# A change to a kernel

A Trainium2 kernel in raw Bass. Each change is traced through the code before it is run; then its result is given, and at the end why.

## The inputs

From the reference program:

~~~python
D_MODEL = 1024
BATCH = 1
SEQ = 256
DEPTH = 2
ATTN_WIDTH = D_MODEL // 2
HEAD_DIM = 64
N_ATTN_HEADS = ATTN_WIDTH // HEAD_DIM
DILATED_PATTERNS = ((128, 1), (512, 4), (2048, 16))
REL_BUCKETS = 32
REL_MAX_DISTANCE = 1024
SSM_WIDTH = D_MODEL - ATTN_WIDTH
SSM_GROUP = 16
SSM_GROUPS = SSM_WIDTH // SSM_GROUP
SSM_STATE = 64
STEP_MIN = 1e-3
STEP_MAX = 1e-1
PEER_HEADS = 8
PEER_KEYS = 128
PEER_EXPERTS = PEER_KEYS * PEER_KEYS
PEER_QUERY_DIM = 128
PEER_TOPK = 16
PEER_CHUNK = 128
EPS = 1e-6
NEG_INF = -1e30
kernel_name = "hybrid_dilated_attn_s5_peer_encoder"
_drawn_inputs = setup_inputs
def setup_inputs(seed: int = 0) -> dict:
    key = jax.random.key(seed)
    ks = jax.random.split(key, 24)
    f32 = jnp.float32
    def nrm(k, shape, scale):
        return jax.random.normal(k, shape, f32) * scale
    mix_in = 3 * ATTN_WIDTH + SSM_WIDTH
    ssm_shape = (DEPTH, 2, SSM_GROUPS, SSM_STATE)
    return {
        "x": nrm(ks[0], (BATCH, SEQ, D_MODEL), 1.0),
        "w_in": nrm(ks[1], (DEPTH, D_MODEL, mix_in), D_MODEL ** -0.5),
        "w_out": nrm(ks[2], (DEPTH, D_MODEL, D_MODEL), D_MODEL ** -0.5),
        "rel_bias": nrm(ks[3], (REL_BUCKETS, N_ATTN_HEADS), 0.5),
        "g_attn": 1.0 + nrm(ks[4], (DEPTH, ATTN_WIDTH), 0.05),
        "g_ssm": 1.0 + nrm(ks[5], (DEPTH, SSM_WIDTH), 0.05),
        "norm_mix": 1.0 + nrm(ks[6], (DEPTH, D_MODEL), 0.05),
        "norm_ffn": 1.0 + nrm(ks[7], (DEPTH, D_MODEL), 0.05),
        "lam_re": -0.5 + nrm(ks[8], ssm_shape, 0.01),
        "lam_im": math.pi * jnp.arange(SSM_STATE, dtype=f32) + nrm(ks[9], ssm_shape, 0.01),
        "log_step": jax.random.uniform(ks[10], (DEPTH, 2, SSM_GROUPS), f32,
                                       minval=math.log(STEP_MIN), maxval=math.log(STEP_MAX)),
        "b_re": nrm(ks[11], (DEPTH, 2, SSM_GROUPS, SSM_STATE, SSM_GROUP), (2 * SSM_GROUP) ** -0.5),
        "b_im": nrm(ks[12], (DEPTH, 2, SSM_GROUPS, SSM_STATE, SSM_GROUP), (2 * SSM_GROUP) ** -0.5),
        "c_re": nrm(ks[13], (DEPTH, 2, SSM_GROUPS, SSM_GROUP, SSM_STATE), (2 * SSM_STATE) ** -0.5),
        "c_im": nrm(ks[14], (DEPTH, 2, SSM_GROUPS, SSM_GROUP, SSM_STATE), (2 * SSM_STATE) ** -0.5),
        "d_skip": nrm(ks[15], (DEPTH, SSM_WIDTH), 1.0),
        "w_glu": nrm(ks[16], (DEPTH, SSM_WIDTH, 2 * SSM_WIDTH), SSM_WIDTH ** -0.5),
        "w_query": nrm(ks[17], (DEPTH, D_MODEL, PEER_HEADS * PEER_QUERY_DIM), D_MODEL ** -0.5),
        "sub_keys": nrm(ks[18], (DEPTH, 2, PEER_HEADS, PEER_KEYS, PEER_QUERY_DIM // 2),
                         (PEER_QUERY_DIM // 2) ** -0.5),
        "expert_u": nrm(ks[19], (DEPTH, PEER_EXPERTS, D_MODEL), D_MODEL ** -0.5),
        "expert_v": nrm(ks[20], (DEPTH, PEER_EXPERTS, D_MODEL), PEER_HEADS ** -0.5),
        "norm_final": 1.0 + nrm(ks[21], (D_MODEL,), 0.05),
    }
def setup_inputs(seed=0):
    import zlib
    import numpy as np
    out = dict(_drawn_inputs(seed))
    spreads = {}
    factors = {}
    for name, (base, spread) in spreads.items():
        noise = np.random.default_rng([zlib.crc32(name.encode()), seed]).standard_normal(out[name].shape)
        drawn = base * np.exp(spread * noise) if base else spread * noise
        out[name] = __import__('jax').numpy.asarray(drawn.astype(out[name].dtype))
    for name, factor in factors.items():
        out[name] = (out[name] * factor).astype(out[name].dtype)
    return out
~~~

## The kernel

This version passes the check below. Parts that the changes do not touch are left out, as marked.

~~~python
import concourse.bass as bass
from concourse import mybir
from contextlib import ExitStack
F32 = mybir.dt.float32
F32R = mybir.dt.float32r
U32 = mybir.dt.uint32
ALU = mybir.AluOpType
ACT = mybir.ActivationFunctionType
AX = mybir.AxisListType
P = 128
D = 1024
S = 256
DEPTH = 2
AW = 512
# ... lines 15 to 17 left out
DC = D // P
TT = S // P
NT = 8
PH = 8
PK = 128
TOPK = 16
# ... lines 24 to 28 left out
INV_TWO_PI = 0.15915494309189535
TWO_PI_BELOW = 6.28318501
HALF_PI = 1.5707963267948966
# ... lines 32 to 37 stand in the diff
    with ctx:
        def sb(name, shape, dt=F32):
            return ctx.enter_context(nc.sbuf_tensor(name, shape, dt))
        def sem(name):
            return ctx.enter_context(nc.semaphore(name))
        cst = sb("cst", [P, NCONST])
        ident, antiident, iota = cst[:, 0:P], cst[:, P:2 * P], cst[:, 2 * P:3 * P]
        steps_ab = cst[:, 3 * P:3 * P + 32]
        iota16 = cst[:, 2 * P:2 * P + TOPK]
        gain = sb("gain", [P, 28])
        g_mix, g_ffn, g_cat, d_skip = gain[:, 0:8], gain[:, 8:16], gain[:, 16:24], gain[:, 24:28]
        tiny = sb("tiny", [P, 4])
# ... lines 50 to 56 stand in the diff
        w_hl = [sb(f"w_hl{i}", [P, 2, S], F32R) for i in range(2)]
# ... lines 58 to 63 stand in the diff
        def take(words):
            at[0] += words
            assert at[0] <= PK * S
            return arena[:, at[0] - words:at[0]]
        xs_f = take(TT * D)
        xs = xs_f.rearrange("p (a n) -> p a n", a=TT)
# ... lines 70 to 82 stand in the diff
        tab = take(2 * NT * S).rearrange("p (s n t) -> p s n t", s=2, n=NT)
        turn_f = take(2 * 2 * S)
        turn = turn_f.rearrange("p (s r t) -> p s r t", s=2, r=2)
        turn2 = take(2 * 2 * S).rearrange("p (s r t) -> p s r t", s=2, r=2)
        drive = take(2 * 2 * S).rearrange("p (s r t) -> p s r t", s=2, r=2)
        state = take(2 * 2 * S).rearrange("p (s r t) -> p s r t", s=2, r=2)
        outc = take(2 * 2 * S).rearrange("p (s r t) -> p s r t", s=2, r=2)
        outs = take(2 * 2 * S).rearrange("p (s r t) -> p s r t", s=2, r=2)
        w_out_sb = arena[:, big:big + DC * D].rearrange("p (k n) -> p k n", k=DC)
        xn = arena[:, big:big + TT * D].rearrange("p (a n) -> p a n", a=TT)
        b_f = take(NT * 2 * P)
        b_sb = b_f.rearrange("p (n r m) -> p n r m", n=NT, r=2)
        mixT = b_f.rearrange("p (k t) -> p k t", k=DC)
        c_raw = take(NT * 2 * 32).rearrange("p (n r m) -> p n r m", n=NT, r=2)
        c_sb = take(3 * NT * 32).rearrange("p (j n m) -> p j n m", j=3, n=NT)
        probs_f = take(4 * S)
        probs = probs_f.rearrange("p (s t) -> p s t", s=4)
# ... lines 100 to 106 stand in the diff
        par = take(3 * 32).rearrange("p (k n) -> p k n", k=3)
        sm = take(24 * 32).rearrange("p (k n) -> p k n", k=24)
        stat = take(32)
        sel0 = at[0]
        wq_slot = bias_f[:, 0:2048].rearrange("p (s k n) -> p s k n", s=2, k=DC)
        key_slot = bias_f[:, 2048:2048 + 2 * P].rearrange("p (s n) -> p s n", s=2)
        at[0] = big
        def again(words):
            return take(words)
        qh = again(S)
# ... lines 117 to 128 left out
        sel = again(3 * TT * PH * TOPK).rearrange("p (k a h j) -> p k a h j", k=3, a=TT, h=PH)
# ... lines 130 to 136 left out
        ps = ctx.enter_context(nc.psum_tensor("ps", [P, 8, 512], F32))
# ... lines 138 to 150 left out
        s_layer = sem("s_layer")
# ... lines 152 to 155 left out
        s_hT = sem("s_hT")
# ... lines 157 to 162 left out
        s_proj = sem("s_proj")
# ... lines 164 to 167 left out
        s_c = sem("s_c")
        s_bu = sem("s_bu")
        s_pp = sem("s_pp")
        s_drive = sem("s_drive")
        s_state = sem("s_state")
        s_outs = sem("s_outs")
        s_outc = sem("s_outc")
        s_y = sem("s_y")
        s_ysum = sem("s_ysum")
        s_yT = sem("s_yT")
# ... lines 178 to 180 left out
        s_ptr = sem("s_ptr")
        s_pT = sem("s_pT")
        s_pv = sem("s_pv")
        s_attn = sem("s_attn")
# ... lines 185 to 194 left out
        s_spill = sem("s_spill")
        s_wq = [sem(f"s_wq{i}") for i in range(2)]
        s_q = sem("s_q")
        s_qh = sem("s_qh")
        s_sc = sem("s_sc")
        s_sc_sb = sem("s_sc_sb")
        s_sc_used = sem("s_sc_used")
        s_topd = sem("s_topd")
        s_gexp = sem("s_gexp")
        s_sel = sem("s_sel")
        s_seltr = sem("s_seltr")
        s_selT = sem("s_selT")
        s_hhi = sem("s_hhi")
# ... lines 208 to 214 stand in the diff
        s_u_hi = sem("s_u_hi")
        s_v_hi = sem("s_v_hi")
        s_u_lo = sem("s_u_lo")
        s_v_lo = sem("s_v_lo")
        s_u_mm = sem("s_u_mm")
        s_v_mm = sem("s_v_mm")
        s_gelu = sem("s_gelu")
        s_wt = sem("s_wt")
# ... lines 223 to 227 left out
        def col(ap, i, n=1):
            return ap[:, bass.ds(i, n)]
# ... lines 230 to 232 left out
        def _(sp):
# ... lines 234 to 242 left out
            def load_u(l, c, s):
                sp.dma_start(u_raw[s][:, :, :], expert_u[bass.ds(l * PK + c, 1), :, :]
                             .rearrange("o p n -> (o p) n").rearrange("p (k n) -> p k n", k=DC)).then_inc(s_u_ld[s], 16)
            def load_v(l, c, s):
                sp.dma_start(v_raw[s][:, :], expert_v[bass.ds(l * PK + c, 1), :, :]
                             .rearrange("o p n -> (o p) n")).then_inc(s_v_ld[s], 16)
            with sp.Fori(0, DEPTH) as l:
                sp.wait_ge(s_layer, 1 + l)
                sp.dma_start(gain[:, :], gains[bass.ds(l, 1), :, :].rearrange("o p n -> (o p) n"))\
                    .then_inc(s_gain, 16)
                sp.dma_start(par, ssm_par[bass.ds(l, 1), :, :, :].rearrange("o p k n -> (o p) k n"))\
                    .then_inc(s_par, 16)
# ... lines 255 to 261 stand in the diff
                    sp.dma_start(w_slot_f, w_in[bass.ds(it, 1), :, :].rearrange("o p n -> (o p) n"))\
                        .then_inc(s_w, 16)
                    sp.wait_ge(s_bu, 1 + it * NT)
                    sp.dma_start(b_f, ssm_b[bass.ds(it, 1), :, :].rearrange("o p n -> (o p) n"))\
                        .then_inc(s_bc, 16)
                    sp.wait_ge(s_c, 1 + it)
                    sp.dma_start(c_raw, ssm_c[bass.ds(it, 1), :, :].rearrange("o p n -> (o p) n")
                                 .rearrange("p (n r m) -> p n r m", n=NT, r=2)).then_inc(s_bc, 16)
                sp.wait_ge(s_proj, 1 + (l + 1) * 3 * NQ)
                sp.dma_start(w_glu_sb, w_glu[bass.ds(l, 1), :, :].rearrange("o p n -> (o p) n")
                             .rearrange("p (k n) -> p k n", k=4)).then_inc(s_wglu, 16)
                sp.wait_ge(s_y, 1 + (l + 1) * NT * NQ)
                sp.dma_start(w_out_sb, w_out[bass.ds(l, 1), :, :].rearrange("o p n -> (o p) n")
# ... lines 275 to 297 stand in the diff
            sp.dma_start(gfin, norm_final.partition_broadcast(P)).then_inc(s_gfin, 16)
            sp.wait_ge(s_fin, 1)
            sp.dma_start(out.rearrange("(a p) n -> p a n", p=P), xn).then_inc(s_out, 16)
            sp.wait_ge(s_out, 16)
        @block.tensor
        def _(pe):
# ... lines 304 to 313 left out
            with pe.Fori(0, DEPTH) as l:
# ... lines 315 to 317 left out
                with pe.Fori(0, NQ) as q:
                    it = l * NQ + q
                    pe.wait_ge(s_hT, (2 * l + 1) * DC)
                    pe.wait_ge(s_bias, 16 * (l + 1))
                    pe.wait_ge(s_w, 16 * (it + 1))
                    pe.wait_ge(s_attn, 1 + it)
                    pe.wait_ge(s_pT, 1 + it * 2)
                    for kind, bank, o in ((3, 4, 0), (0, 0, 0), (1, 0, S)):
# ... lines 326 to 328 left out
                        if kind != 0:
                            m.then_inc(s_proj, 1)
# ... lines 331 to 334 left out
                    m.then_inc(s_proj, 1)
                    def b_product(n):
                        if n < 2:
                            pe.wait_ge(s_pp, 1 + it * NT)
                        else:
                            pe.wait_ge(s_pp, 1 + it * NT + n - 1)
# ... lines 341 to 343 left out
                        m.then_inc(s_bu, 1)
                    def c_product(n):
                        pe.wait_ge(s_outc, 1 + it * NT + n + 1)
# ... lines 347 to 353 left out
                        m.then_inc(s_y, 1)
# ... lines 355 to 362 left out
                    def prob_transposes(head):
# ... lines 364 to 369 left out
                        m.then_inc(s_ptr, 1)
                    def values(head):
                        pe.wait_ge(s_pT, 1 + it * 2 + head + 1)
# ... lines 373 to 385 left out
                    pe.wait_ge(s_ysum, 1 + it)
                    pe.wait_ge(s_c, 1 + it + 1)
# ... lines 388 to 398 left out
                pe.wait_ge(s_yT, 1 + NQ * (l + 1))
                pe.wait_ge(s_attn, 1 + NQ * (l + 1))
# ... lines 401 to 409 left out
                pe.wait_ge(s_mixT, (l + 1) * DC)
                pe.wait_ge(s_wout, 16 * (l + 1))
                for a in range(TT):
                    for half in range(2):
                        for k in range(DC):
                            m = pe.matmul(ps[:, 4 + 2 * a + half, :], mixT[:, k, a * P:(a + 1) * P],
                                          w_out_sb[:, k, half * 512:(half + 1) * 512],
                                          start=(k == 0), stop=(k == DC - 1))
# ... lines 418 to 460 stand in the diff
                            m = pe.matmul(ps[:, 4 + s, 0:S], u_hl[s][:, wp, k, :], h_hl[:, hp_, k, :],
                                          start=(k == 0 and j == 0), stop=(k == DC - 1 and j == 2))
                    m.then_inc(s_u_mm, 1)
                def down(c, s, first=False, last=False):
                    n = l * PK + c
                    pe.wait_ge(s_v_lo, n + 1)
                    pe.wait_ge(s_wt, n + 1)
                    terms = ((0, 0), (0, 1), (1, 0))
                    for a in range(TT):
                        for j, (wp, vp) in enumerate(terms):
                            for half in range(2):
                                m = pe.matmul(ps[:, 2 * a + half, :], w_hl[s][:, wp, a * P:(a + 1) * P],
# ... lines 473 to 488 stand in the diff
            def fenced():
                act.activation(fence[0:1, 0:1], fence[0:1, 1:2], ACT.Copy)
            act.wait_ge(s_toep_mm, 1)
            act.activation(toep_sb, ps[0:NH, 0, :], ACT.Copy).then_inc(s_toep_sb, 1)
# ... lines 493 to 495 left out
            with act.Fori(0, DEPTH) as l:
                act.wait_ge(s_xin, 16)
                act.wait_ge(s_layer, 1 + l)
# ... lines 499 to 514 left out
                for c in range(DC):
                    act.wait_ge(s_tr, l * DC + c // 2 + 1)
                    act.activation(hT[:, c, :], ps[:, c // 2, (c % 2) * S:(c % 2 + 1) * S], ACT.Copy,
                                   scale=g_mix[:, c:c + 1]).then_inc(s_hT, 1)
                with act.Fori(0, NQ) as q:
# ... lines 520 to 526 left out
                    act.wait_ge(s_proj, 1 + it * 3 + 1)
                    act.wait_ge(s_ysum, 1 + it)
                    act.activation(uT, ps[:, 4, 0:S], ACT.Copy).then_inc(s_u_sb, 1)
                    act.activation(uTr, ps[:, 4, 0:S][:, ::-1], ACT.Copy).then_inc(s_u_sb, 1)
                    act.wait_ge(s_proj, 1 + it * 3 + 2)
                    act.activation(qT, ps[:, 0, 0:S], ACT.Copy, scale=HD ** -0.5).then_inc(s_qkv_sb, 1)
                    act.activation(kT, ps[:, 0, S:2 * S], ACT.Copy).then_inc(s_qkv_sb, 1)
                    act.wait_ge(s_proj, 1 + it * 3 + 3)
# ... lines 535 to 543 left out
                    for head in range(2):
                        act.wait_ge(s_ptr, 1 + it * 2 + head + 1)
                        act.activation(pT, ps[:, 4, :].rearrange("p (s a n) -> p s a n", s=2, a=TT), ACT.Copy)\
                            .then_inc(s_pT, 1)
                    act.drain()
                    act.wait_ge(s_ysum, 1 + it + 1)
                    fenced()
                    act.activation(yT[:, bass.ds(q, 1), :].rearrange("p o n -> p (o n)"), ysum[:, 1, :],
                                   ACT.Gelu).then_inc(s_yT, 1)
# ... lines 553 to 555 left out
                act.wait_ge(s_attn, 1 + NQ * (l + 1))
# ... lines 557 to 565 left out
                for c in range(DC):
                    act.wait_ge(s_mixtr, l * (DC // 2) + c // 2 + 1)
# ... lines 568 to 576 left out
                for c in range(DC):
                    act.wait_ge(s_tr, l * DC + DC // 2 + c // 2 + 1)
                    act.activation(hT[:, c, :], ps[:, c // 2, (c % 2) * S:(c % 2 + 1) * S], ACT.Copy,
# ... lines 580 to 635 stand in the diff
                if a:
                    act.drain()
                squares(xs[:, a, :], D, a, turn_f)
            act.drain()
            act.activation(stat[:, 2:4], stat[:, 0:2], ACT.Sqrt, bias=eps_c, scale=1.0 / D).then_inc(s_rms, 1)
        @block.vector
        def _(dve):
            dve.memset(rel_sb, 1.0).then_inc(s_relones, 1)
# ... lines 644 to 652 stand in the diff
            with dve.Fori(0, DEPTH) as l:
                dve.wait_ge(s_rms, 3 * l + 1)
                dve.reciprocal(stat[:, 4:6], stat[:, 2:4])
# ... lines 656 to 723 left out
                with dve.Fori(0, NQ) as q:
# ... lines 725 to 728 left out
                    dve.wait_ge(s_outc, 1 + it * NT)
                    dve.wait_ge(s_tr, l * DC + DC // 2)
# ... lines 731 to 734 left out
                    tt(tab[:, 0, :, :], tab[:, 0, :, :], tab[:, 1, :, :], ALU.subtract).then_inc(s_turns, 1)
# ... lines 736 to 738 left out
                    def turn_in(n):
                        s = n % 2
                        dve.wait_ge(s_bu, 1 + it * NT + n + 1)
                        if n < 2:
                            dve.wait_ge(s_drive, 1 + it * NT)
                        else:
                            dve.wait_ge(s_drive, 1 + it * NT + n - 1)
                        src = ps[:, 5 + s, :].rearrange("p (r t) -> p r t", r=2)
                        tt(turn[:, s, :, :], src, two(1, n), ALU.mult)
                        tt(turn2[:, s, :, :], src, two(0, n), ALU.mult).then_inc(s_pp, 1)
                    def scan(n):
                        s = n % 2
                        dve.wait_ge(s_drive, 1 + it * NT + n + 1)
                        if n < 2:
                            dve.wait_ge(s_y, 1 + it * NT)
                        else:
                            dve.wait_ge(s_y, 1 + it * NT + n - 1)
                        r_all = col(mag, q * NT + n).broadcast_to([P, S])
                        for r in range(2):
                            dve.tensor_tensor_scan(state[:, s, r, :], r_all, drive[:, s, r, :], 0.0,
                                                   ALU.mult, ALU.add).then_inc(s_state, 1)
                        dve.wait_ge(s_state, 1 + 2 * (it * NT + n + 1))
# ... lines 761 to 766 left out
                    def attn_out():
# ... lines 768 to 774 left out
                        m.then_inc(s_attn, 1)
# ... lines 776 to 784 left out
                    dve.wait_ge(s_y, 1 + (it + 1) * NT)
                    dve.scalar_tensor_tensor(ysum[:, 0, :], uT, col(d_skip, q), ps[:, 7, 0:S], ALU.mult, ALU.add)
                    dve.drain()
                    dve.wait_ge(s_yT, 1 + it)
                    tt(ysum[:, 1, :], ysum[:, 0, :], ps[:, 7, S:2 * S][:, ::-1], ALU.add).then_inc(s_ysum, 1)
# ... lines 790 to 799 left out
                for a in range(TT):
                    for half in range(2):
                        dve.wait_ge(s_wo, 4 * l + 2 * a + half + 1)
# ... lines 803 to 812 left out
                tt(h_hl[:, 1, :, :], hT, h_hl[:, 0, :, :].bitcast(F32), ALU.subtract).then_inc(s_hlo, 1)
# ... lines 814 to 824 left out
                    for a, b, v, i in zip(src, spare, vals, idx):
                        m = dve.max_index(i[:, 8:16], v[:, 8:16], b)
                    return m
                with dve.Fori(0, PH) as h:
                    ih = l * PH + h
                    dve.wait_ge(s_sc_sb, 1 + ih + 1)
                    dve.memset(fence[:, 0:1], 0.0)
                    pairs = [(b, a) for b in range(2) for a in range(TT)]
                    top16([sc[:, b, a, :] for b, a in pairs], [sc2[:, b, a, :] for b, a in pairs],
                          [t16[:, b, a, :] for b, a in pairs], [i16u[:, b, a, :] for b, a in pairs])\
                        .then_inc(s_sc_used, 1)
                    dve.drain()
# ... lines 837 to 851 left out
                    for b in range(2):
                        for a in range(TT):
                            tt(pick[:, b, a, :, :], rank[:, b, a, :].unsqueeze(2).broadcast_to([P, 16, 16]),
                               over(iota16, 16), ALU.is_equal)
# ... lines 856 to 859 left out
                    dve.drain()
                    for b in range(2):
                        dve.tensor_reduce(sel[:, b, :, bass.ds(h, 1), :].rearrange("p a o j -> p a (o j)"),
                                          pick[:, b, :, :, :], AX.X, ALU.add)
                    dve.drain()
                dve.memset(fence[:, 0:1], 0.0).then_inc(s_topd, 1)
                dve.wait_ge(s_gexp, l + 1)
                dve.tensor_reduce(gsum, sel[:, 2, :, :, :], AX.X, ALU.add)
                dve.drain()
                dve.reciprocal(gsum, gsum)
# ... lines 870 to 917 stand in the diff
                        o = xs[:, a, half * 512:(half + 1) * 512]
                        m = tt(o, o, ps[:, 2 * a + half, :], ALU.add)
                m.then_inc(s_layer, 1)
# ... lines 921 to 927 left out
            m.then_inc(s_fin, 1)
        @block.gpsimd
# ... lines 930 to 935 stand in the diff
                    def f(i):
                        return sm[:, i, bass.ds(q * NT, NT)].unsqueeze(2).broadcast_to([P, NT, 32])
# ... lines 938 to 940 left out
                    pool.wait_ge(s_ptr, 1 + it * 2)
# ... lines 942 to 946 left out
                    pool.wait_ge(s_y, 1 + it * NT)
                    tt(c_sb[:, 0, :, :], c_tmp[:, 0, :, :], c_tmp[:, 1, :, :], ALU.subtract)
                    tt(c_sb[:, 1, :, :], c_tmp[:, 1, :, :], c_tmp[:, 0, :, :], ALU.subtract)
                    tt(c_sb[:, 2, :, :], c_tmp[:, 2, :, :], c_tmp[:, 3, :, :], ALU.add).then_inc(s_c, 1)
                    def drives(n):
                        s = n % 2
                        pool.wait_ge(s_pp, 1 + it * NT + n + 1)
                        if n < 2:
                            pool.wait_ge(s_state, 1 + 2 * it * NT)
                        else:
                            pool.wait_ge(s_state, 1 + 2 * (it * NT + n - 1))
                        tt(drive[:, s, 0, :], turn[:, s, 0, :], turn2[:, s, 1, :], ALU.add)
                        tt(drive[:, s, 1, :], turn[:, s, 1, :], turn2[:, s, 0, :], ALU.subtract)\
                            .then_inc(s_drive, 1)
                    drives(0)
                    for n in range(NT):
                        if n + 1 < NT:
                            drives(n + 1)
                        pool.wait_ge(s_state, 1 + 2 * (it * NT + n + 1))
                        if n < 2:
                            pool.wait_ge(s_y, 1 + it * NT)
                        else:
# ... lines 969 to 974 stand in the diff
    import concourse.bacc as bacc
    from concourse.bass_utils import run_bass_kernel_spmd
# ... lines 977 to 1036 left out
~~~

## The check

Each version is built for the chip and then run in the instruction-level simulator with its race detector on. The run must end, and the outputs must be finite and agree with the reference within bounds. A version can fail by a data race, a semaphore race, a deadlock, NaN or inf, wrong values, a read of memory that it has not written, or a refusal by the build. The simulator fills memory that was never written with NaN and refuses most reads of bytes that still belong to an earlier tile.

## Change 1, to the kernel above

~~~diff
--- before.py
+++ after.py
@@ -32,6 +32,8 @@
 LOWEST = -3.0e38
 NCONST = 3 * P + 32
 TOEP = 2 * S
+EARLY = 32
+HOT = 8
 def encoder(nc, x, w_in, w_out, w_glu, w_query, keys, expert_u, expert_v, rel_bias, gains,
             norm_final, ssm_par, ssm_b, ssm_c, consts, bucket_rows, out):
     ctx = ExitStack()
@@ -50,7 +52,6 @@
         eps_c, half_pi_c = tiny[:, 0:1], tiny[:, 1:2]
         fence = sb("fence", [P, 2])
         sel_T = sb("sel_T", [P, 3, S])
-        hot = sb("hot", [P, 4, 2, P])
         h_hl = sb("h_hl", [P, 2, DC, S], F32R)
         u_hl = [sb(f"u_hl{i}", [P, 2, DC, P], F32R) for i in range(2)]
         v_hl = [sb(f"v_hl{i}", [P, 2, D], F32R) for i in range(2)]
@@ -58,6 +59,8 @@
         u_raw = [sb(f"u_raw{i}", [P, DC, P]) for i in range(2)]
         v_raw = [sb(f"v_raw{i}", [P, D]) for i in range(2)]
         act_w = sb("act_w", [P, 2, S])
+        hot1 = v_raw[0][:, :].rearrange("p (j n) -> p j n", j=HOT)
+        hot2 = v_raw[1][:, :].rearrange("p (j n) -> p j n", j=HOT)
         arena = sb("arena", [P, PK * S])
         gates = arena[:, :].rearrange("p (c t) -> p c t", t=S)
         at = [0]
@@ -70,13 +73,15 @@
         w_slot_f = take(DC * 512)
         w_slot = w_slot_f.rearrange("p (k m n) -> p k m n", k=DC, m=4)
         w_glu_sb = w_slot_f.rearrange("p (k n) -> p k n", k=4)
-        hT_f = take(DC * S)
-        hT = hT_f.rearrange("p (k t) -> p k t", k=DC)
-        mixn = hT_f.rearrange("p (a n) -> p a n", a=TT)
         slots = take(4 * S)
         uT, uTr, qT, kT = (slots[:, i * S:(i + 1) * S] for i in range(4))
         ssm = slots.rearrange("p (a n) -> p a n", a=TT)
         v_sb = take(TT * P).rearrange("p (a n) -> p a n", a=TT)
+        attn = take(TT * AW).rearrange("p (a n) -> p a n", a=TT)
+        assert at[0] >= EARLY * S
+        hT_f = take(DC * S)
+        hT = hT_f.rearrange("p (k t) -> p k t", k=DC)
+        mixn = hT_f.rearrange("p (a n) -> p a n", a=TT)
         bias_f = take(NH * 3 * P)
         bias = bias_f.rearrange("p (h n) -> p h n", h=NH)
         big = at[0]
@@ -100,7 +105,6 @@
         c_tmp = probs_f.rearrange("p (j n m) -> p j n m", j=4, n=NT)
         angle_t = probs_f.rearrange("p (n j) -> p n j", j=32)
         pT = take(2 * S).rearrange("p (s a t) -> p s a t", s=2, a=TT)
-        attn = take(TT * AW).rearrange("p (a n) -> p a n", a=TT)
         yT = take(4 * S).rearrange("p (k t) -> p k t", k=4)
         ysum = take(2 * S).rearrange("p (s t) -> p s t", s=2)
         angle = take(NQ * NT * 32).rearrange("p (n j) -> p n j", j=32)
@@ -208,7 +212,7 @@
         s_hlo = sem("s_hlo")
         s_hot = sem("s_hot")
         s_hot_free = sem("s_hot_free")
-        s_gmm = sem("s_gmm")
+        s_gmul = sem("s_gmul")
         s_gates = sem("s_gates")
         s_u_ld = [sem(f"s_u_ld{i}") for i in range(2)]
         s_v_ld = [sem(f"s_v_ld{i}") for i in range(2)]
@@ -255,7 +259,6 @@
                 sp.dma_start(bias, overlap).then_inc(s_bias, 16)
                 for s in range(2):
                     load_u(l, s, s)
-                    load_v(l, s, s)
                 with sp.Fori(0, NQ) as q:
                     it = l * NQ + q
                     sp.wait_ge(s_proj, 1 + it * 3)
@@ -275,23 +278,39 @@
                              .rearrange("p (k n) -> p k n", k=DC)).then_inc(s_wout, 16)
                 sp.wait_ge(s_x1, l + 1)
                 sp.dma_start(x_d.ap(), xs_f).then_inc(s_spill, 16)
-                with sp.Fori(0, PH // 2) as hp:
+                def load_head(h, s):
+                    ih = l * PH + h
+                    sp.dma_start(wq_slot[:, s, :, :], w_query[bass.ds(ih, 1), :, :]
+                                 .rearrange("o p n -> (o p) n").rearrange("p (k n) -> p k n", k=DC))\
+                        .then_inc(s_wq[s], 16)
+                    sp.dma_start(key_slot[:, s, :], keys[bass.ds(ih, 1), :, :]
+                                 .rearrange("o p n -> (o p) n")).then_inc(s_wq[s], 16)
+                def next_u(c, s):
+                    sp.wait_ge(s_u_lo, l * PK + c - 1)
+                    load_u(l, c, s)
+                def next_v(c, s):
+                    sp.wait_ge(s_v_lo, l * PK + c - 1)
+                    load_v(l, c, s)
+                for s in range(2):
+                    load_head(s, s)
+                with sp.Fori(0, PH // 2 - 1) as hp:
                     for s in range(2):
-                        ih = l * PH + hp * 2 + s
-                        if s == 0:
-                            sp.wait_ge(s_sc, 1 + ih)
-                        sp.dma_start(wq_slot[:, s, :, :], w_query[bass.ds(ih, 1), :, :]
-                                     .rearrange("o p n -> (o p) n").rearrange("p (k n) -> p k n", k=DC))\
-                            .then_inc(s_wq[s], 16)
-                        sp.dma_start(key_slot[:, s, :], keys[bass.ds(ih, 1), :, :]
-                                     .rearrange("o p n -> (o p) n")).then_inc(s_wq[s], 16)
-                with sp.Fori(0, PK // 2 - 1) as i:
+                        for j in range(4):
+                            next_u(hp * 8 + s * 4 + j + 2, j % 2)
+                        sp.wait_ge(s_sc, 1 + l * PH + hp * 2 + s + 1)
+                        load_head(hp * 2 + s + 2, s)
+                for j in range(8):
+                    next_u(EARLY - 8 + j + 2, j % 2)
+                sp.wait_ge(s_gates, 4 + (l + 1) * (S // 4))
+                for s in range(2):
+                    load_v(l, s, s)
+                with sp.Fori(0, EARLY // 2) as i:
                     for s in range(2):
-                        n = l * PK + i * 2 + s + 1
-                        sp.wait_ge(s_u_lo, n)
-                        load_u(l, i * 2 + s + 2, s)
-                        sp.wait_ge(s_v_lo, n)
-                        load_v(l, i * 2 + s + 2, s)
+                        next_v(i * 2 + s + 2, s)
+                with sp.Fori(0, (PK - EARLY) // 2 - 1) as i:
+                    for s in range(2):
+                        next_u(i * 2 + s + EARLY + 2, s)
+                        next_v(i * 2 + s + EARLY + 2, s)
                 sp.wait_ge(s_wt, (l + 1) * PK)
                 sp.dma_start(xs_f, x_d.ap()).then_inc(s_xback, 16)
             sp.wait_ge(s_layer, 1 + DEPTH)
@@ -418,43 +437,10 @@
                         m.then_inc(s_wo, 1)
                 pe.wait_ge(s_xn, 2 * l + 2)
                 transposes(xn, s_tr)
-                with pe.Fori(0, PH // 2) as hp:
-                    for s in range(2):
-                        ih = l * PH + hp * 2 + s
-                        if s == 0:
-                            pe.wait_ge(s_hT, (2 * l + 2) * DC)
-                        pe.wait_ge(s_wq[s], 32 * (l * (PH // 2) + hp + 1))
-                        for k in range(DC):
-                            m = pe.matmul(ps[:, 4 + s, 0:S], wq_slot[:, s, k, :], hT[:, k, :],
-                                          start=(k == 0), stop=(k == DC - 1))
-                        m.then_inc(s_q, 1)
-                        pe.wait_ge(s_qh, ih + 1)
-                        pe.wait_ge(s_sc_sb, 1 + ih)
-                        for half in range(2):
-                            for a in range(TT):
-                                m = pe.matmul(ps[:, half, a * PK:(a + 1) * PK],
-                                              qh[half * 64:half * 64 + 64, a * P:(a + 1) * P],
-                                              key_slot[half * 64:half * 64 + 64, s, :], start=True, stop=True)
-                        m.then_inc(s_sc, 1)
-                pe.wait_ge(s_sel, l + 1)
-                for k in range(3):
-                    for a in range(TT):
-                        m = pe.transpose(ps[:, 2 + k // 2, (k % 2) * S + a * P:(k % 2) * S + (a + 1) * P],
-                                         sel[:, k, a, :, :].rearrange("p h j -> p (h j)"), ident)
-                m.then_inc(s_seltr, 1)
-                with pe.Fori(0, S // 8) as i:
-                    for j in range(8):
-                        tok = l * S + i * 8 + j
-                        if j % 4 == 0:
-                            pe.wait_ge(s_gates, (l * (S // 8) + i) * 2 + j // 4 + 1)
-                        pe.wait_ge(s_hot, tok + 1)
-                        m = pe.matmul(ps[:, 6 + j // 4, (j % 4) * P:(j % 4 + 1) * P], hot[:, j % 4, 1, :],
-                                      hot[:, j % 4, 0, :], start=True, stop=True)
-                        m.then_inc(s_hot_free, 1)
                 def up(c, s):
                     n = l * PK + c
                     pe.wait_ge(s_u_lo, n + 1)
-                    pe.wait_ge(s_gelu, 1 + (l * PK if isinstance(c, int) else n - 1))
+                    pe.wait_ge(s_gelu, 2 + n - 1)
                     terms = ((0, 0), (0, 1), (1, 0))
                     for k in range(DC):
                         for j, (wp, hp_) in enumerate(terms):
@@ -473,16 +459,58 @@
                                               v_hl[s][:, vp, half * 512:(half + 1) * 512],
                                               start=(first and j == 0), stop=(last and j == 2))
                     m.then_inc(s_v_mm, 1)
-                pe.wait_ge(s_hlo, l + 1)
-                pe.wait_ge(s_selT, l + 1)
-                up(0, 0)
-                up(1, 1)
+                with pe.Fori(0, PH // 2) as hp:
+                    for s in range(2):
+                        ih = l * PH + hp * 2 + s
+                        if s == 0:
+                            pe.wait_ge(s_hT, (2 * l + 2) * DC)
+                        pe.wait_ge(s_wq[s], 32 * (l * (PH // 2) + hp + 1))
+                        for k in range(DC):
+                            m = pe.matmul(ps[:, 6, 0:S], wq_slot[:, s, k, :], hT[:, k, :],
+                                          start=(k == 0), stop=(k == DC - 1))
+                        m.then_inc(s_q, 1)
+                        pe.wait_ge(s_hlo, l + 1)
+                        for j in range(2):
+                            up(hp * 8 + s * 4 + j, j)
+                        pe.wait_ge(s_qh, ih + 1)
+                        pe.wait_ge(s_sc_sb, 1 + ih)
+                        for half in range(2):
+                            for a in range(TT):
+                                m = pe.matmul(ps[:, half, a * PK:(a + 1) * PK],
+                                              qh[half * 64:half * 64 + 64, a * P:(a + 1) * P],
+                                              key_slot[half * 64:half * 64 + 64, s, :], start=True, stop=True)
+                        m.then_inc(s_sc, 1)
+                        for j in range(2):
+                            up(hp * 8 + s * 4 + j + 2, j)
+                pe.wait_ge(s_sel, l + 1)
+                for k in range(3):
+                    for a in range(TT):
+                        m = pe.transpose(ps[:, 2 + k // 2, (k % 2) * S + a * P:(k % 2) * S + (a + 1) * P],
+                                         sel[:, k, a, :, :].rearrange("p h j -> p (h j)"), ident)
+                m.then_inc(s_seltr, 1)
+                with pe.Fori(0, S // 16) as i:
+                    pe.wait_ge(s_selT, l + 1)
+                    for j in range(16):
+                        tok = l * S + i * 16 + j
+                        if j % 4 == 0:
+                            pe.wait_ge(s_gates, (l * (S // 16) + i) * 4 + j // 4 + 1)
+                        pe.wait_ge(s_hot, tok + 1)
+                        m = pe.matmul(ps[:, j // 4, (j % 4) * P:(j % 4 + 1) * P], hot2[:, j % HOT, :],
+                                      hot1[:, j % HOT, :], start=True, stop=True)
+                        m.then_inc(s_hot_free, 1)
                 down(0, 0, first=True)
-                with pe.Fori(0, PK // 2 - 1) as i:
-                    up(i * 2 + 2, 0)
-                    down(i * 2 + 1, 1)
-                    up(i * 2 + 3, 1)
-                    down(i * 2 + 2, 0)
+                down(1, 1)
+                with pe.Fori(0, EARLY // 2 - 1) as i:
+                    for s in range(2):
+                        down(i * 2 + s + 2, s)
+                up(EARLY, 0)
+                with pe.Fori(0, (PK - EARLY) // 2 - 1) as i:
+                    up(i * 2 + EARLY + 1, 1)
+                    down(i * 2 + EARLY, 0)
+                    up(i * 2 + EARLY + 2, 0)
+                    down(i * 2 + EARLY + 1, 1)
+                up(PK - 1, 1)
+                down(PK - 2, 0)
                 down(PK - 1, 1, last=True)
         @block.scalar
         def _(act):
@@ -580,56 +608,73 @@
                                    scale=g_ffn[:, c:c + 1]).then_inc(s_hT, 1)
                 act.drain()
                 act.activation(h_hl[:, 0, :, :], hT, ACT.Copy).then_inc(s_hhi, 1)
+                def high_u(c, s, pair):
+                    act.wait_ge(s_u_ld[s], 16 * (l * (PK // 2) + pair + 1))
+                    act.wait_ge(s_u_mm, 2 + l * PK + c - 1)
+                    act.activation(u_hl[s][:, 0, :, :], u_raw[s][:, :, :], ACT.Copy).then_inc(s_u_hi, 1)
+                def high_v(c, s, pair):
+                    act.wait_ge(s_v_ld[s], 16 * (l * (PK // 2) + pair + 1))
+                    act.wait_ge(s_v_mm, 2 + l * PK + c - 1)
+                    act.activation(v_hl[s][:, 0, :], v_raw[s][:, :], ACT.Copy).then_inc(s_v_hi, 1)
+                def gelu_early(c, s):
+                    act.drain()
+                    act.wait_ge(s_u_mm, 2 + l * PK + c + 1)
+                    fenced()
+                    act.activation(gates[:, bass.ds(c, 1), :].rearrange("p o t -> p (o t)"), ps[:, 4 + s, 0:S],
+                                   ACT.Gelu).then_inc(s_gelu, 1)
+                def gelu(c, s):
+                    n = l * PK + c
+                    act.wait_ge(s_u_mm, 2 + n + 1)
+                    act.wait_ge(s_wt, n - 1)
+                    act.activation(act_w[:, s, :], ps[:, 4 + s, 0:S], ACT.Gelu).then_inc(s_gelu, 1)
+                high_u(0, 0, 0)
+                high_u(1, 1, 0)
                 with act.Fori(0, PH // 2) as hp:
                     for s in range(2):
                         ih = l * PH + hp * 2 + s
+                        if s == 0:
+                            act.wait_ge(s_spill, 16 * (l + 1))
                         act.wait_ge(s_q, ih + 1)
-                        act.activation(qh, ps[:, 4 + s, 0:S], ACT.Copy).then_inc(s_qh, 1)
+                        act.activation(qh, ps[:, 6, 0:S], ACT.Copy).then_inc(s_qh, 1)
+                        for j in range(2):
+                            c = hp * 8 + s * 4 + j
+                            gelu_early(c, j)
+                            high_u(c + 2, j, hp * 4 + s * 2 + 1)
                         act.wait_ge(s_sc, 1 + ih + 1)
                         act.wait_ge(s_sc_used, 1 + ih)
                         act.activation(sc, ps[:, 0:2, 0:S].rearrange("p b (a n) -> p b a n", a=TT), ACT.Copy)\
                             .then_inc(s_sc_sb, 1)
+                        for j in range(2):
+                            c = hp * 8 + s * 4 + j + 2
+                            gelu_early(c, j)
+                            high_u(c + 2, j, hp * 4 + s * 2 + 2)
                 act.wait_ge(s_topd, l + 1)
                 act.activation(sel[:, 2, :, :, :], sel[:, 2, :, :, :], ACT.Exp).then_inc(s_gexp, 1)
                 act.wait_ge(s_seltr, l + 1)
                 act.activation(sel_T[:, 0:2, :], ps[:, 2, :].rearrange("p (k t) -> p k t", k=2), ACT.Copy)
                 act.activation(sel_T[:, 2, :], ps[:, 3, 0:S], ACT.Copy).then_inc(s_selT, 1)
-                act.wait_ge(s_spill, 16 * (l + 1))
-                with act.Fori(0, S // 8) as i:
-                    for j in range(2):
+                with act.Fori(0, S // 16) as i:
+                    for j in range(4):
                         act.drain()
-                        act.wait_ge(s_hot_free, 4 + l * S + i * 8 + 4 * j + 4)
+                        act.wait_ge(s_gmul, (l * (S // 16) + i) * 4 + j + 1)
                         fenced()
-                        act.activation(gates[:, :, bass.ds(i * 8 + j * 4, 4)],
-                                       ps[:, 6 + j, :].rearrange("p (t c) -> p c t", c=PK), ACT.Copy)\
-                            .then_inc(s_gates, 1)
-                def split_high(c, pair, s):
-                    n = l * PK + c
-                    act.wait_ge(s_u_ld[s], 16 * (l * (PK // 2) + pair + 1))
-                    if not (isinstance(c, int) and c < 2):
-                        act.wait_ge(s_u_mm, n - 1)
-                    act.activation(u_hl[s][:, 0, :, :], u_raw[s][:, :, :], ACT.Copy).then_inc(s_u_hi, 1)
-                    act.wait_ge(s_v_ld[s], 16 * (l * (PK // 2) + pair + 1))
-                    if not (isinstance(c, int) and c < 2):
-                        act.wait_ge(s_v_mm, 1 + n - 1)
-                    act.activation(v_hl[s][:, 0, :], v_raw[s][:, :], ACT.Copy).then_inc(s_v_hi, 1)
-                def gelu(c, s):
-                    n = l * PK + c
-                    act.wait_ge(s_u_mm, n + 1)
-                    if not (isinstance(c, int) and c < 2):
-                        act.wait_ge(s_wt, n - 1)
-                    act.activation(act_w[:, s, :], ps[:, 4 + s, 0:S], ACT.Gelu).then_inc(s_gelu, 1)
-                act.wait_ge(s_v_mm, 1 + l * PK)
-                split_high(0, 0, 0)
-                split_high(1, 0, 1)
-                for s in range(2):
-                    gelu(s, s)
-                    split_high(s + 2, 1, s)
-                with act.Fori(0, PK // 2 - 2) as i:
+                        act.activation(gates[:, EARLY:PK, bass.ds(i * 16 + j * 4, 4)],
+                                       ps[:, j, :].rearrange("p (t c) -> p c t", c=PK)[:, EARLY:PK, :],
+                                       ACT.Copy).then_inc(s_gates, 1)
+                high_v(0, 0, 0)
+                high_v(1, 1, 0)
+                with act.Fori(0, EARLY // 2 - 1) as i:
                     for s in range(2):
-                        gelu(i * 2 + s + 2, s)
-                        split_high(i * 2 + s + 4, i + 2, s)
+                        high_v(i * 2 + s + 2, s, i + 1)
+                high_v(EARLY, 0, EARLY // 2)
+                with act.Fori(0, (PK - EARLY) // 2 - 1) as i:
+                    for s in range(2):
+                        c = i * 2 + s + EARLY
+                        gelu(c, s)
+                        high_u(c + 2, s, i + EARLY // 2 + 1)
+                        high_v(c + 1, 1 - s, i + EARLY // 2 + s)
                 gelu(PK - 2, 0)
+                high_v(PK - 1, 1, PK // 2 - 1)
                 gelu(PK - 1, 1)
             act.wait_ge(s_layer, 1 + DEPTH)
             for a in range(TT):
@@ -644,9 +689,11 @@
             dve.memset(fence[:, :], 0.0)
             dve.memset(eps_c, EPS)
             dve.memset(half_pi_c, HALF_PI).then_inc(s_memset, 1)
-            dve.sem_inc(s_hot_free, 4)
-            dve.sem_inc(s_gates, 2)
-            for counter in (s_layer, s_proj, s_bu, s_c, s_attn, s_pT, s_pp, s_drive, s_y, s_state, s_outc, s_ysum, s_yT, s_ptr, s_sc, s_sc_sb, s_sc_used, s_v_mm, s_gelu):
+            dve.sem_inc(s_hot_free, HOT)
+            dve.sem_inc(s_gates, 4)
+            for counter in (s_u_mm, s_v_mm, s_gelu):
+                dve.sem_inc(counter, 2)
+            for counter in (s_layer, s_proj, s_bu, s_c, s_attn, s_pT, s_pp, s_drive, s_y, s_state, s_outc, s_ysum, s_yT, s_ptr, s_sc, s_sc_sb, s_sc_used):
                 dve.sem_inc(counter, 1)
             def tt(o, a, b, op):
                 return dve.tensor_tensor(o, a, b, op)
@@ -870,48 +917,65 @@
                 dve.drain()
                 tt(sel[:, 2, :, :, :], sel[:, 2, :, :, :], gsum.unsqueeze(3).broadcast_to([P, TT, PH, TOPK]),
                    ALU.mult).then_inc(s_sel, 1)
-                with dve.Fori(0, S // 8) as i:
+                with dve.Fori(0, S // 16) as i:
                     dve.wait_ge(s_selT, l + 1)
-                    for j in range(8):
-                        tok = l * S + i * 8 + j
-                        dve.wait_ge(s_hot_free, tok + 1)
-                        t = i * 8 + j
-                        dve.tensor_scalar(hot[:, j % 4, 0, :], iota, col(sel_T[:, 0, :], t),
-                                          col(sel_T[:, 2, :], t), ALU.is_equal, ALU.mult)
-                        dve.tensor_scalar(hot[:, j % 4, 1, :], iota, col(sel_T[:, 1, :], t), None,
-                                          ALU.is_equal).then_inc(s_hot, 1)
-                def split_low(c, s):
-                    n = l * PK + c
-                    dve.wait_ge(s_u_hi, n + 1)
-                    tt(u_hl[s][:, 1, :, :], u_raw[s][:, :, :], u_hl[s][:, 0, :, :].bitcast(F32), ALU.subtract)\
-                        .then_inc(s_u_lo, 1)
-                    dve.wait_ge(s_v_hi, n + 1)
+                    def gated_rows(g):
+                        for j in range(4 * g, 4 * g + 4):
+                            dve.wait_ge(s_hot_free, l * S + i * 16 + j + 1)
+                            t = i * 16 + j
+                            dve.tensor_scalar(hot1[:, j % HOT, :], iota, col(sel_T[:, 0, :], t),
+                                              col(sel_T[:, 2, :], t), ALU.is_equal, ALU.mult)
+                            dve.tensor_scalar(hot2[:, j % HOT, :], iota, col(sel_T[:, 1, :], t), None,
+                                              ALU.is_equal).then_inc(s_hot, 1)
+                    def gate_early(g):
+                        dve.wait_ge(s_gelu, 2 + l * PK + EARLY)
+                        dve.wait_ge(s_hot_free, HOT + l * S + i * 16 + 4 * g + 4)
+                        place = gates[:, 0:EARLY, bass.ds(i * 16 + g * 4, 4)]
+                        tt(place, place, ps[:, g, :].rearrange("p (t c) -> p c t", c=PK)[:, 0:EARLY, :],
+                           ALU.mult).then_inc(s_gmul, 1)
+                    gated_rows(0)
+                    gated_rows(1)
+                    gate_early(0)
+                    gated_rows(2)
+                    gate_early(1)
+                    gated_rows(3)
+                    gate_early(2)
+                    gate_early(3)
+                def low_v(c, s):
+                    dve.wait_ge(s_v_hi, l * PK + c + 1)
                     tt(v_hl[s][:, 1, :], v_raw[s][:, :], v_hl[s][:, 0, :].bitcast(F32), ALU.subtract)\
                         .then_inc(s_v_lo, 1)
+                def weights_early(c, s):
+                    dve.wait_ge(s_v_mm, 2 + l * PK + c - 1)
+                    g = gates[:, bass.ds(c, 1), :].rearrange("p o t -> p (o t)")
+                    dve.tensor_scalar(w_hl[s][:, 0, :], g, 1.0, None, ALU.mult)
+                    dve.drain()
+                    tt(w_hl[s][:, 1, :], g, w_hl[s][:, 0, :].bitcast(F32), ALU.subtract).then_inc(s_wt, 1)
                 def weights(c, s):
                     n = l * PK + c
-                    dve.wait_ge(s_gelu, 1 + n + 1)
-                    if not (isinstance(c, int) and c < 2):
-                        dve.wait_ge(s_v_mm, 1 + n - 1)
+                    dve.wait_ge(s_gelu, 2 + n + 1)
+                    dve.wait_ge(s_v_mm, 2 + n - 1)
                     g = gates[:, bass.ds(c, 1), :].rearrange("p o t -> p (o t)")
                     tt(w_hl[s][:, 0, :], act_w[:, s, :], g, ALU.mult)
                     tt(act_w[:, s, :], act_w[:, s, :], g, ALU.mult)
                     dve.drain()
                     tt(w_hl[s][:, 1, :], act_w[:, s, :], w_hl[s][:, 0, :].bitcast(F32), ALU.subtract)\
                         .then_inc(s_wt, 1)
-                dve.wait_ge(s_gates, 2 + (l + 1) * (S // 4))
-                split_low(0, 0)
-                split_low(1, 1)
-                for s in range(2):
-                    weights(s, s)
-                    split_low(s + 2, s)
-                with dve.Fori(0, PK // 2 - 2) as i:
+                with dve.Fori(0, EARLY // 2) as i:
                     for s in range(2):
-                        weights(i * 2 + s + 2, s)
-                        split_low(i * 2 + s + 4, s)
+                        weights_early(i * 2 + s, s)
+                        low_v(i * 2 + s, s)
+                low_v(EARLY, 0)
+                with dve.Fori(0, (PK - EARLY) // 2 - 1) as i:
+                    dve.wait_ge(s_gates, 4 + (l + 1) * (S // 4))
+                    for s in range(2):
+                        c = i * 2 + s + EARLY
+                        weights(c, s)
+                        low_v(c + 1, 1 - s)
                 weights(PK - 2, 0)
+                low_v(PK - 1, 1)
                 weights(PK - 1, 1)
-                dve.wait_ge(s_v_mm, 1 + (l + 1) * PK)
+                dve.wait_ge(s_v_mm, 2 + (l + 1) * PK)
                 dve.wait_ge(s_xback, 16 * (l + 1))
                 for a in range(TT):
                     for half in range(2):
@@ -930,6 +994,10 @@
         def _(pool):
             def tt(o, a, b, op):
                 return pool.tensor_tensor(o, a, b, op)
+            def low_u(l, c, s):
+                pool.wait_ge(s_u_hi, l * PK + c + 1)
+                tt(u_hl[s][:, 1, :, :], u_raw[s][:, :, :], u_hl[s][:, 0, :, :].bitcast(F32), ALU.subtract)\
+                    .then_inc(s_u_lo, 1)
             with pool.Fori(0, DEPTH) as l:
                 with pool.Fori(0, NQ) as q:
                     it = l * NQ + q
@@ -969,6 +1037,12 @@
                             pool.wait_ge(s_y, 1 + it * NT + n - 1)
                         tt(outc[:, n % 2, :, :], state[:, n % 2, :, :], over(tab[:, 1, n, :], 2), ALU.mult)\
                             .then_inc(s_outc, 1)
+                with pool.Fori(0, EARLY // 2 + 1) as i:
+                    for s in range(2):
+                        low_u(l, i * 2 + s, s)
+                with pool.Fori(0, (PK - EARLY) // 2 - 1) as i:
+                    for s in range(2):
+                        low_u(l, i * 2 + s + EARLY + 2, s)
 def kernel(x, w_in, w_out, rel_bias, g_attn, g_ssm, norm_mix, norm_ffn, lam_re, lam_im, log_step,
            b_re, b_im, c_re, c_im, d_skip, w_glu, w_query, sub_keys, expert_u, expert_v, norm_final):
     import numpy as np
~~~

### Trace

1. The diff, in order.
- Constants `EARLY = 32` and `HOT = 8`.
- `hot` is removed. `hot1` and `hot2` become views of `v_raw[0]` and `v_raw[1]`.
- Arena: `hT_f` moves behind `slots`, `v_sb` and `attn`, and `attn` moves forward.
- Semaphore `s_gmm` becomes `s_gmul`.
- SP: early `load_v` goes, head loads are prefetched, `next_u`/`next_v` are paced by `s_u_lo`/`s_v_lo`, and `load_v` follows `s_gates`.
- PE: q goes to bank 6, four `up`s run per head (banks 4, 5), and gate matmuls use banks 0 to 3, 16 tokens a trip.
- ACT: `high_u`, `high_v`, `gelu_early` into `gates[:, c<32]`, and late gates copied for c from 32.
- DVE: bases 2 for `s_u_mm`, `s_v_mm`, `s_gelu`, 8 for `s_hot_free`, 4 for `s_gates`; `gate_early`, `weights_early`, `low_v`.
- Pool: `low_u`, 34 + 94 = 128 per layer.

2. Arena. `xs_f` 2048 + `w_slot_f` 4096 + `slots` 1024 + `v_sb` 256 + `attn` 1024 = 8448 words, and EARLY*S = 8192, so the assert holds. `hT_f` is 8448 to 10495, `bias_f` 10496 to 13567. Does an early gelu hit live data? `xs` is covered by `act.wait_ge(s_spill, 16 * (l + 1))`. The projection weights and `attn` are consumed before `s_x1` and the xn transposes. `hT`, `wq_slot` and `sel` lie above 8192. No live overlap appears. SBUF shrinks by `hot`, 4 KiB per partition.

3. `u` stream. `high_u(c)` waits `s_u_mm >= 2 + l*PK + c - 1`: c=0 needs 1 and c=1 needs 2, both from the base; c=2 needs 3, which is up(0). In layer 1, c=0 needs 129, so 127 ups. `low_u` waits `s_u_hi`, then SP `next_u(c)` waits `s_u_lo >= c-1`, which is low_u(c-2), the last reader of that slot. Load pairs: c+2 = hp*8+s*4+j+2 is pair hp*4+s*2+1, matching the argument. SP covers c=2..25 in its loop, 26..33 after it, then 34..127. Counts agree. Pool's operands are all in SBUF, so they are legal there.

4. Does the head loop deadlock? PE runs q(0), up 0, up 1, waits `s_qh`, scores, up 2, up 3. ACT runs qh, gelu 0, high 2, gelu 1, high 3, waits `s_sc`, copies scores, gelu 2, high 4, gelu 3, high 5. SP reaches next_u(5), needs low_u(3), needs high 3, needs up(1): available before its wait for scores 0. Heads 0 and 1 are prefetched; head 2 is loaded after scores 0. Every wait is met. Bank 6 is rewritten only after PE's `s_qh` wait of the earlier head; `up(c+2)` waits `s_gelu >= 2+n-1`, which is gelu c. Those banks are guarded.

5. `fenced()` inside the head loop. ACT's helper is `act.activation(fence[0:1, 0:1], fence[0:1, 1:2], ACT.Copy)`, a write of `fence[0,0]`. The new `gelu_early` calls it for every c of 0..31. The unchanged DVE head loop has `dve.memset(fence[:, 0:1], 0.0)` right after `dve.wait_ge(s_sc_sb, 1 + ih + 1)`, also writing `fence[0,0]`. Does anything order the pair?

Head 0, layer 0: ACT copies scores and increments `s_sc_sb` to 2. DVE is released and memsets. ACT goes on to `gelu_early(2, 0)`, which waits `s_u_mm >= 2+2+1 = 5`, then calls `fenced()`. That count comes from up(2), which depends on `s_u_lo` (Pool) and `s_gelu` (ACT); `s_hlo` was reached before the head loop. None of these follows DVE's memset of head 0. In the other direction, DVE waits only for the score copy, which precedes this `fenced()`. So two engines write the same four bytes unordered.

Middle head ih=3: `gelu_early(14)` and `(15)` after the copy face the same memset. The next ACT wait on DVE is `s_sc_used` one head later, after gelus 2, 3, 4 and 5 have called the helper. Head 7: gelus 30 and 31 stand against its memset, and `s_topd` is waited only afterwards. Before the change the visible calls nearby came in the gates loop, after `s_topd` and `s_selT`, so they were ordered behind the head memsets. `act.drain()` concerns ACT alone. This suspicion stands.

6. Gate loop. Bank g is written after `s_gates >= (l*16+i)*4+g+1`: trip 0 uses base 4, trip 1 group 0 needs 5, the ACT copy of trip 0 group 0. DVE `gate_early(g)` waits `s_hot_free >= 8 + ... + 4g + 4`, all four tokens done. ACT follows `s_gmul`. Banks 2 and 3 held the sel transposes, and PE waits `s_selT`. One PSUM input in the multiply is legal. Hot slots: token 8 waits 9, which is token 0 done. Rows 0 and 1 need only the base 8, so the three engines advance.

7. `v_raw` as one-hot store. SP loads v after `s_gates >= 4+(l+1)*64`, behind the last `s_gmul`, behind the last matmul. In layer 1 DVE's hot writes follow ACT's high_v through `s_v_hi`, and DVE's own low_v reads through its wait on `s_v_mm` at the end of layer 0. These accesses are ordered.

8. After the gate loop, the last trip ends with `gate_early(3)` at i=15, writing `gates[:, 0:32, 252:256]`. The next DVE work is `weights_early(0, 0)`: `dve.wait_ge(s_v_mm, 2 + l * PK + c - 1)` needs 1 in layer 0, met by the base 2, then `tensor_scalar` reads `gates[:, 0, :]`, including columns 252 to 255 just written. Is there a drain or wait on `s_gmul` or `s_gates`? The drain comes after this read, and the `s_gates` wait sits in the later loop. The Trainium skill, in its VectorE perf-modes page, says a same-engine read after write is not made safe by the automatic flush between Vector instructions and needs a semaphore. The kernel itself puts `dve.drain()` or a wait on `s_state` between such pairs. What the end of `Fori` adds is not shown. Chunk 1 onwards is covered by `low_v(0)` waiting `s_v_hi`, which chains through `s_gates`. Only chunk 0 is exposed.

9. Tail. `down(0)`, `down(1)`, then 15 pairs reach c=31; `up(32)`, 47 trips reach up 126 and down 125; then up 127, down 126, down 127. ACT `gelu(c)` waits `s_wt >= n-1`; for c=32 that is 31, freeing `act_w` use. `high_v` and `low_v` reach 127. The reload of `xs_f` waits `s_wt` for all 128 chunks. Counts close.

10. Weighing. Step 5 is an unordered cross-engine write pair on `fence[0,0]` in the first head of layer 0, independent of schedule, and its values hardly matter to the result, so a detector would see it rather than a comparison. Step 8 is a second unordered pair, met later. No deadlock or wrong count was found. The forecast is a data race, first on `fence`. The doubt left is whether the detector counts these few fence bytes.

Verdict before the run: it fails with a data race (chance of passing: 17 in 100).

### Result

The version failed with a data race.

~~~text
RaceCondition: Single-core race (core 0)
WRITE(fence) without proper synchronization with prior op WRITE(fence) which is DVE instruction #264, but this WRITE is only synchronized with DVE instructions through #263.
Prior Instruction I-2675 : DVE Memset wait:S[s_sc_sb]>=R[DVE_tmp_2672] out=[dt.float32@fence_set:[[2, 128], [1, 1]]] mode=Const constant=0 
Current Instruction I-1854 : ACT Activation wait:S[s_u_mm]>=R[Activation_tmp_1851] out=[dt.float32@fence_set:[[2, 1], [1, 1]]] in=[dt.float32@fence_set+1:[[2, 1], [1, 1]], 0, 1, 0] func=ActivationFunctionType.Copy 
~~~

## Trying a fix

Step 5 found it: ACT I-1854, `fenced()` behind `s_u_mm`, overwrites what DVE I-2675, #264, memset behind `s_sc_sb`, while ACT is synchronized only through #263. `fenced()` needs its own word, which covers every call. Step 8's unguarded read gets a drain.

~~~diff
--- before.py
+++ after.py
@@ -51,5 +51,5 @@
         tiny = sb("tiny", [P, 4])
         eps_c, half_pi_c = tiny[:, 0:1], tiny[:, 1:2]
-        fence = sb("fence", [P, 2])
+        fence = sb("fence", [P, 4])
         sel_T = sb("sel_T", [P, 3, S])
         h_hl = sb("h_hl", [P, 2, DC, S], F32R)
@@ -516,5 +516,5 @@
         def _(act):
             def fenced():
-                act.activation(fence[0:1, 0:1], fence[0:1, 1:2], ACT.Copy)
+                act.activation(fence[0:1, 2:3], fence[0:1, 1:2], ACT.Copy)
             act.wait_ge(s_toep_mm, 1)
             act.activation(toep_sb, ps[0:NH, 0, :], ACT.Copy).then_inc(s_toep_sb, 1)
@@ -962,4 +962,5 @@
                     tt(w_hl[s][:, 1, :], act_w[:, s, :], w_hl[s][:, 0, :].bitcast(F32), ALU.subtract)\
                         .then_inc(s_wt, 1)
+                dve.drain()
                 with dve.Fori(0, EARLY // 2) as i:
                     for s in range(2):
~~~

ACT now writes column 2 and the printed DVE head-loop memsets write column 0, so the reported pair no longer overlaps. The initial memset still covers column 1, which ACT reads. The drain orders `gate_early(3)` before `weights_early(0, 0)`. No count changes, and two more words per partition fit easily in what `hot` gave back. A hidden race in the reordered early chunks or in a left-out line is the remaining risk, so passing is likely but not sure. Chance of passing: 77 in 100.

The patched version passed the check.

The run confirms that giving ACT's helper its own word ends the race; the patched version was not run on a chip. The patch cures the overlap without ordering the engines and gives up two words per partition, no part of the change. The column split also serves the `s_topd` memset, which stands after the head loop. No run tested the drain alone, so its need is not proven.

## Why change 1 failed

The deciding rule is the checker's, as the message shows: two engines may not write one byte range with no order between them, and the check failed here although both writes put 0.0 there.

In the earlier kernel the helper's nearby calls stood in the gates loop, behind `s_topd`, so the head-loop memsets were already ordered before them.

On a chip this pair looks harmless from the printed code: both write 0.0, and no printed line reads `fence[0,0]`. That is not run.

The trace in hindsight. Step 5 decided it: it named both writes and the missing chain. It passes over the second memset, the one carrying `s_topd`, which is exposed to the late gelus 30 and 31 of head 7.

One detail in step 5 is off: the gelus 2, 3, 4 and 5 that it counts before the next `s_sc_used` wait are those of head 0, and for head 3 they are 14, 15, 16 and 17. Recounted, steps 2, 3 and 9 hold: 8448 arena words against 8192, 127 ups for 129, `s_u_lo` counts 34 + 94, loads 25, 33 and 127, tail up 126 and down 125.

Step 8 named a second suspected fault, chunk 0 read by `weights_early(0, 0)` right after `gate_early(3)`. In the patched version a `dve.drain()` stands before that loop. The failing run stopped earlier, so that suspicion was not tested, and what the end of `Fori` adds stays open. The result settles the doubt whether the detector counts the `fence` bytes.

To carry over. When a change adds calls to a helper that writes a shared scratch cell, list every other engine's access to that cell and find what orders each new call against it, or give the helper a cell of its own, even where the values do not matter.
